# A change to a kernel

A Trainium2 kernel in raw Bass. Each change is traced through the code before it is run; then its result is given, and at the end why.

## The inputs

From the reference program:

~~~python
D_MODEL = 1024
BATCH = 1
SEQ = 256
DEPTH = 1
DELTA_HEAD_DIM = 128
DELTA_WIDTH = D_MODEL // 2
N_DELTA_HEADS = DELTA_WIDTH // DELTA_HEAD_DIM
SHORT_CONV = 5
CHUNK = 64
POOL_WINDOWS = (2, 4, 8, 16)
N_POOL_GROUPS = len(POOL_WINDOWS)
POOL_WIDTH = D_MODEL - DELTA_WIDTH
POOL_GROUP_DIM = POOL_WIDTH // N_POOL_GROUPS
MIX_WIDTH = DELTA_WIDTH + POOL_WIDTH
IN_COLS = 4 * DELTA_WIDTH + 4 * N_DELTA_HEADS + POOL_WIDTH
N_EXPERTS = 16
EC_CAPACITY = 2
EXPERT_FF = 2 * D_MODEL
RMS_EPS = 1e-6
D_MIX = D_MODEL
A_HEADS = 8
A_HEAD_DIM = 64
A_WIDTH = A_HEADS * A_HEAD_DIM
IDX_HEADS = 8
IDX_DIM = 32
TOPK_MAX = 256
B_HEADS = 4
B_KEY_DIM = 64
B_VAL_DIM = 128
B_WIDTH = B_HEADS * B_VAL_DIM
B_KEY_WIDTH = B_HEADS * B_KEY_DIM
GATE_RANK = 16
GATE_NORMALIZER = 16.0
N_BUCKETS = 32
MAX_DISTANCE = 128
D_FF = ((8 * D_MODEL + 3 * 256 - 1) // (3 * 256)) * 256
EPS = 1e-6
NEG = -1e30
D_IN = sum(SPLIT_SIZES)
_drawn_inputs = setup_inputs
def setup_inputs(seed=0):
    out = dict(first_inputs(seed))
    for name, value in second_inputs(seed + 1).items():
        if name != "x":
            out[name + "_2"] = value
    return out
def setup_inputs(seed=0):
    import zlib
    import numpy as np
    out = dict(_drawn_inputs(seed))
    spreads = {}
    factors = {'head_norm_w': 3.006,
     'b_gate_2': 8.0,
     'gla_norm_2': 6.703,
     'norm_ffn_2': 3.933,
     'norm_final_2': 8.042,
     'rel_bias_2': 5.717}
    for name, (base, spread) in spreads.items():
        noise = np.random.default_rng([zlib.crc32(name.encode()), seed]).standard_normal(out[name].shape)
        drawn = base * np.exp(spread * noise) if base else spread * noise
        out[name] = __import__('jax').numpy.asarray(drawn.astype(out[name].dtype))
    for name, factor in factors.items():
        out[name] = (out[name] * factor).astype(out[name].dtype)
    return out
~~~

## The kernel

This version passes the check below. Parts that the changes do not touch are left out, as marked.

~~~python
from contextlib import ExitStack
import math
import numpy as np
import concourse.bass as bass
from concourse import mybir
P = 128
T = 256
TT = T // P
D = 1024
DK = D // P
EPS = 1e-6
H = 4
DH = 128
W5 = H * DH
CHUNK = 64
TAPS = 5
PAD = TAPS // 2
POOL_WINDOWS = (2, 4, 8, 16)
N_EXPERTS = 16
CAP = 2 * T // N_EXPERTS
FF = 2 * D
SLOT = 4096
RING = 8
A_HEADS = 8
A_DIM = 64
IDX_HEADS = 8
IDX_DIM = 32
TOPK = min(256, T // 4)
B_DK = 64
GATE_RANK = 16
GATE_NORM = 16.0
D_FF = ((8 * D + 3 * 256 - 1) // (3 * 256)) * 256
NEG = -1e30
TAKEN = -2.0 ** 127
# ... lines 35 to 37 left out
ALU = mybir.AluOpType
ACT = mybir.ActivationFunctionType
AX = mybir.AxisListType
LEVELS = (1, 2, 4, 8, 16, 32)
# ... lines 42 to 87 left out
VEC_ROWS = (("norm_mix_w", 8), ("norm_ffn_w", 8), ("norm_mix_2", 8), ("norm_ffn_2", 8), ("pool_scale", 4),
            ("gla_norm_2", 4), ("b_gate_2", 2), ("head_norm_w", 1), ("conv_w", TAPS * 12))
VEC_AT = {}
# ... lines 91 to 94 left out
N_VEC = _at
SUMSQ = {'x': 0, 'o': 2, 'h1': 4, 'h2': 6, 'ob': 10, 'h3': 12, 'out': 14}
ROOT = {'x': 0, 'o': 1, 'h1': 3, 'h2': 5, 'ob': 7, 'h3': 9, 'out': 11}
RMS = {'x': 0, 'h1': 1, 'h2': 3, 'n2': 4, 'h3': 5}
NORMED = {'x': 0, 'h1': 2, 'n2': 4, 'h3': 6}
XT = {'x': 0, 'h1': 4, 'x2': 8, 'x3': 12}
CHAN = {'x': 0, 'h1': 4, 'x2': 8, 'x3': 12}
SLOT_LOADS = {"first": [0] * RING, "mix1": [2, 2, 2, 2, 2, 0, 0, 0], "experts": [2, 2, 2, 3, 3, 0, 1, 1]}
SLOT_LOADS["second"] = [n + 3 * N_EXPERTS // 2 for n in SLOT_LOADS["experts"]]
SLOT_LOADS["ffn"] = [n + m for n, m in zip(SLOT_LOADS["second"], (3, 3, 3, 3, 3, 2, 0, 3))]
PIECES = {'x': 0, 'mix1': 4, 'x2': 8, 'mix2': 12, 'x3': 16, 'h': 20}
class Signals(dict):
    def __getattr__(self, name):
        return self[name]
def build(nc, io, out):
    x_in = io["x"].rearrange("b (tt p) d -> (b p) tt d", p=P)
    cst_in = io["shape_consts"]
    CST_W = cst_in.shape[1]
    _, where = shape_constants()
    KEEP_W = where["invcnt"][0]
    ctx = ExitStack()
    with ctx:
        def sb(name, shape, dt=F32):
            return ctx.enter_context(nc.sbuf_tensor(name, shape, dt))
        def sb_r(name, shape):
            with nc.sbuf_tensor(name + "_r", shape, F32R) as rounded:
                pass
            return sb(name, shape), rounded
        with ExitStack() as slots:
            ring_r = [slots.enter_context(nc.sbuf_tensor(f"slot_r{s}", [P, SLOT], F32R)) for s in range(RING)]
        ring = sb("ring", [P, RING, SLOT])
        hres = sb("hres", [P, TT, D])
        chan, chan_r = sb_r("chan", [P, DK, T])
        tokm, tokm_r = sb_r("tokm", [P, TT, D])
        cst = sb("cst", [P, KEEP_W])
# ... lines 130 to 137 left out
        bank = [ctx.enter_context(nc.psum_tensor(f"bank{i}", [P, 512], F32)) for i in range(8)]
        def const(name, n=None):
            at, w = where[name]
            return cst[:, at:at + (w if n is None else n)]
        ident, ones = const("ident"), const("ones")
        used_cols = [0]
        def col(n):
            used_cols[0] += n
            assert used_cols[0] <= 264
            return cols[:, used_cols[0] - n:used_cols[0]]
# ... lines 148 to 164 left out
        def sems(names):
            S.update((n, ctx.enter_context(nc.semaphore(n))) for n in names.split())
        S = Signals()
        sems("dve_chain act_chain pool_chain")
        sems("sumsq_ready root_ready rms_ready normed_ready xT_out chan_ready")
        sems("x_in cst_in vec_in gpar_in wab_in poolw_in invcnt_in")
        slot_in = [ctx.enter_context(nc.semaphore(f"slot_in{s}")) for s in range(RING)]
        def landed(slot, when, n=1):
            return 16 * (SLOT_LOADS[when][slot] + n)
        def vec(name, i=0, n=None):
            a = VEC_AT[name] + i
            return vecT[:, a:a + (1 if n is None else n)]
        def bc(ap, shape):
            return ap.unsqueeze(len(shape) - 1).to_broadcast(shape)
        cin = work0[:, 0:12 * (T + 2 * PAD)].rearrange("p (j t) -> p j t", j=12)
        n0 = 12 * (T + 2 * PAD)
# ... lines 181 to 185 left out
        vT = ring[:, 5, 12 * T:16 * T].rearrange("p (j t) -> p j t", j=H)
        UP = T + 16
        cu = ring[:, 6, 0:4 * UP].rearrange("p (g t) -> p g t", g=4)
        sA = ring[:, 6, 4 * UP:8 * UP].rearrange("p (g t) -> p g t", g=4)
        sB = ring[:, 6, 8 * UP:12 * UP].rearrange("p (g t) -> p g t", g=4)
        invcnt = ring[:, 7, 0:4 * T].rearrange("p (g t) -> p g t", g=4)
        kT, qT = qk[:, 0], qk[:, 1]
        ktok, vtok = tokm[:, 0], tokm[:, 1]
        ktok = ktok.rearrange("p (t j d) -> p t j d", t=TT, j=H)
        vtok = vtok.rearrange("p (t j d) -> p t j d", t=TT, j=H)
        oacc = chan[:, 0:4, :].rearrange("p a (b f) -> p (a b f)", b=1).rearrange("p (t w) -> p t w", t=TT)
        state = chan[:, 4:8, :].rearrange("p a f -> p (a f)").rearrange("p (d w) -> p d w", d=2)
        def work(i):
            return work0[:, W5 * i:W5 * (i + 1)] if i < 12 else ring[:, 5, W5 * (i - 12):W5 * (i - 11)]
        KB, AB, VB, QB, UB, ZB = (0, 1), 2, (3, 4), (5, 6), (7, 0), (1, 2)
        sems("vrow_T vec_ready")
        sems("kqv_proj ab_proj u_proj z_proj kqv_evac ab_used u_evac z_ready pads_ready")
        sems("conv_done conv_act sq_ready sumsq_out norm_sqrt norm_ready norm_bc_out qk_ready beta_ready soft_act")
        sems("pool_diff pool_out poolT_ready")
        sems("tokT_out tok_ready graw_ready gcol_out gexp_in gexp_ready gcols_ready state_ready")
        sems("gbc_out prep_out dec_sub dec_exp qdec_exp egb_ready nt_ready qkT_ready pool_scaled")
        sems("lt_ready p1_out p1_copied x_out x_ready uw_out uw_ready")
        sems("w_out_done vnew_ready sp_out o_used eps_ready og_ready odT_out odT_ready mix_out h1_ready")
        cumU = (const("cum_f"), const("cum_b"))
        DEC, NT, XM, XTM, P1M, QKT, VB_, KBG, KDEC, QDEC = range(10)
        def gtile(g, which):
            return work(10 * g + which)
        def heads(ap):
            return ap.rearrange("p (h c) -> p h c", h=H)
        def level_tile(g):
            return ring[:, 7, (2 + g) * W5:(3 + g) * W5]
        def tile_of(r, g):
            return r if g == 0 else 1 - r
        def hs(h):
            return slice(h * P, (h + 1) * P)
        def x_count(r, li, g, part):
            steps = 4 * li + (g + 1 if li == len(LEVELS) - 1 else 2 * g + part + 1)
            return (4 * len(LEVELS) - 2) * r + steps
        def x_out_count(r, li, g, part):
            return x_count(r, li, g, part) - 4 * (r + 1)
        def half_of(g, j):
            return j if g == 0 else 1 - j
        def mix1_pe(pe):
# ... lines 229 to 250 left out
            for r in range(2):
                for g in range(2):
                    t, b0 = tile_of(r, g), 4 * g
                    tok = slice(t * P, (t + 1) * P)
                    if r == 1:
                        pe.wait_ge(S.o_used, 4)
                        pe.wait_ge(S.state_ready, 2 + 4)
                    for h in range(H):
# ... lines 259 to 269 left out
                for li in range(len(LEVELS)):
                    last = li == len(LEVELS) - 1
                    for g in range(2):
                        b0, lt = 4 * g, level_tile(g)
                        pe.wait_ge(S.lt_ready, 12 * r + 2 * li + g + 1)
                        if li == 0:
                            pe.wait_ge(S.egb_ready, 2 * r + g + 1)
                        else:
                            pe.wait_ge(S.x_ready, x_count(r, li - 1, g, 0))
                        for h in range(H):
                            ins = pe.matmul(bank[b0][:, hs(h)], lt[:, hs(h)], ident if li == 0 else gtile(g, XM)[:, hs(h)],
                                            start=True, stop=True)
                        ins.then_inc(S.p1_out, 1)
                    if li == 0:
                        continue
                    for g in range(2):
                        b0 = 4 * g
                        pe.wait_ge(S.p1_copied, 10 * r + 2 * (li - 1) + g + 1)
                        pe.wait_ge(S.x_ready, x_count(r, li - 1, g, 1))
                        if not last:
                            for h in range(H):
                                ins = pe.matmul(bank[b0 + 1][:, hs(h)], gtile(g, XTM)[:, hs(h)], gtile(g, P1M)[:, hs(h)],
                                          start=True, stop=True)
                            ins.then_inc(S.x_out, 1)
                        for h in range(H):
                            ins = pe.matmul(bank[b0 + 3][:, hs(h)], gtile(g, P1M)[:, hs(h)], gtile(g, XTM)[:, hs(h)],
                                            start=True, stop=True)
                        ins.then_inc(S.x_out, 1)
                for g in range(2):
                    b0 = 4 * g
                    pe.wait_ge(S.x_ready, x_count(r, len(LEVELS) - 1, g, 1))
                    pe.wait_ge(S.pool_scaled, 2 * r + g + 1)
                    pe.wait_ge(S.qkT_ready, 2 * r + g + 1)
# ... lines 303 to 305 left out
                    for h in range(H):
                        ins = pe.matmul(bank[b0][:, hs(h)], gtile(g, KBG)[:, hs(h)], gtile(g, XTM)[:, hs(h)],
                                        start=True, stop=True)
                    ins.then_inc(S.uw_out, 1)
                for j in range(2):
                    step = 2 * r + j
                    for g in range(2):
                        a = half_of(g, j) * CHUNK
                        pe.wait_ge(S.uw_ready, 2 * (2 * r + g + 1))
                        pe.wait_ge(S.state_ready, 2 + 2 * (step - 1) + g + 1 if step else 2)
                        for h in range(H):
# ... lines 317 to 352 left out
        def mix1_act(act):
# ... lines 354 to 356 left out
            for r in range(2):
# ... lines 358 to 368 left out
                for li in range(1, len(LEVELS)):
                    for g in range(2):
                        act.wait_ge(S.p1_out, 12 * r + 2 * li + g + 1)
                        act.activation(gtile(g, P1M), bank[4 * g][:, :], ACT.Copy).then_inc(S.p1_copied, 1)
                for g in range(2):
                    act.wait_ge(S.uw_out, 2 * r + g + 1)
                    act.activation(gtile(g, XM), bank[4 * g + 3][:, :], ACT.Copy).then_inc(S.uw_ready, 1)
                    act.activation(gtile(g, P1M), bank[4 * g][:, :], ACT.Copy).then_inc(S.uw_ready, 1)
                if r == 0:
                    for j in range(2):
                        for g in range(2):
                            a = half_of(g, j) * CHUNK
                            act.wait_ge(S.sp_out, 2 * j + g + 1)
                            act.activation(oacc[a:a + CHUNK, tile_of(r, g)], bank[4 * g + 2][a:a + CHUNK, :],
                                           ACT.Copy).then_inc(S.o_used, 1)
            rel_loads(act)
            for n in range(len(MIX1_SLOTS)):
# ... lines 386 to 396 left out
        def mix1_pool(pool, link):
# ... lines 398 to 400 left out
            for r in range(2):
# ... lines 402 to 407 left out
                for li, m in enumerate(LEVELS):
                    for g in range(2):
# ... lines 410 to 412 left out
                        else:
                            pool.wait_ge(S.p1_out, 12 * r + 2 * (li - 1) + g + 1)
                            if li == 1:
                                pool.wait_ge(S.x_ready, x_count(r, 0, g, 1))
                        pool.tensor_tensor(heads(level_tile(g)), heads(gtile(g, NT)), mask, ALU.mult).then_inc(S.lt_ready, 1)
                    g = (li - 1) // 2
                    t = tile_of(r, g)
# ... lines 420 to 429 left out
        def mix1_dve(dve, link):
# ... lines 431 to 442 left out
            for r in range(2):
# ... lines 444 to 456 left out
                for li in range(len(LEVELS)):
                    last = li == len(LEVELS) - 1
                    for g in range(2):
                        b0 = 4 * g
                        if li == 0:
                            dve.wait_ge(S.p1_out, 12 * r + g + 1)
                            eye = ident.unsqueeze(1).to_broadcast([P, H, P])
                            dve.tensor_tensor(heads(gtile(g, XM)), eye, heads(bank[b0][:, :]), ALU.subtract)\
                                .then_inc(S.x_ready, 1)
                            dve.tensor_tensor(heads(gtile(g, XTM)), eye, heads(level_tile(g)), ALU.subtract)\
                                .then_inc(S.x_ready, 1)
                            continue
                        dve.wait_ge(S.x_ready, x_count(r, li - 1, g, 1))
                        if not last:
                            dve.wait_ge(S.x_out, x_out_count(r, li, g, 0))
                            dve.tensor_tensor(gtile(g, XM), gtile(g, XM), bank[b0 + 1][:, :], ALU.subtract)\
                                .then_inc(S.x_ready, 1)
                        dve.wait_ge(S.x_out, x_out_count(r, li, g, 1))
                        dve.tensor_tensor(gtile(g, XTM), gtile(g, XTM), bank[b0 + 3][:, :], ALU.subtract)\
                            .then_inc(S.x_ready, 1)
                    if li in (1, 2):
                        g = li - 1
# ... lines 479 to 482 left out
                for j in range(2):
                    step = 2 * r + j
                    for g in range(2):
                        a = half_of(g, j) * CHUNK
                        dve.wait_ge(S.uw_ready, 2 * (2 * r + g + 1))
                        dve.wait_ge(S.w_out_done, 2 * step + g + 1)
                        u = gtile(g, XM)[a:a + CHUNK, :]
                        dve.tensor_tensor(u, u, bank[4 * g + 1][a:a + CHUNK, :], ALU.subtract).then_inc(S.vnew_ready, 1)
                    for g in range(2):
                        a = half_of(g, j) * CHUNK
                        dve.wait_ge(S.sp_out, 2 * step + g + 1)
                        if step < 3:
                            dve.wait_ge(S.state_ready, 2 + 2 * (step - 1) + g + 1 if step else 2)
                            for h in range(H):
                                ins = dve.scalar_tensor_tensor(state[:, g, hs(h)], state[:, g, hs(h)],
                                                               egl[:, g, half_of(g, j), h:h + 1], bank[4 * g][:, hs(h)],
                                                               ALU.mult, ALU.add)
                            ins.then_inc(S.state_ready, 1)
                        if r == 1:
                            o = oacc[a:a + CHUNK, tile_of(r, g)]
                            dve.wait_ge(S.o_used, 4)
                            dve.tensor_tensor(o, o, bank[4 * g + 2][a:a + CHUNK, :], ALU.add).then_inc(S.o_used, 1)
            for i, t in enumerate((1, 0)):
                dve.wait_ge(S.o_used, 7 + i)
                squares = work(t)
                link(dve.tensor_tensor(squares, oacc[:, t], oacc[:, t], ALU.mult))
                dve.tensor_reduce(oss[:, t], squares.rearrange("p (h d) -> p h d", d=DH), AX.X, ALU.add).then_inc(S.sumsq_ready, 1)
            for i in range(2):
                dve.wait_ge(S.a_hi, PIECES["mix1"] + i + 1)
                dve.tensor_tensor(ml1[:, 4 + 2 * i:6 + 2 * i], poolT[:, 2 * i:2 * i + 2],
                                  mh1[:, 4 + 2 * i:6 + 2 * i].bitcast(F32), ALU.subtract).then_inc(S.a_lo, 1)
            dve.wait_ge(S.z_ready, 2)
            for i, t in enumerate((1, 0)):
                dve.wait_ge(S.root_ready, ROOT["o"] + i + 1)
                link(dve.reciprocal(oss[:, t], oss[:, t]))
                for h in range(H):
                    ins = dve.scalar_tensor_tensor(oacc[:, t, hs(h)], oacc[:, t, hs(h)], oss[:, t, h:h + 1],
                                                   zs[:, t, hs(h)], ALU.mult, ALU.mult)
                ins.then_inc(S.og_ready, 1)
            for i in range(2):
                dve.wait_ge(S.odT_out, i + 1)
                dve.tensor_scalar(qk[:, 0, 2 * i:2 * i + 2].rearrange("p j t -> p (j t)"), bank[i][:, :], vec("head_norm_w"),
                                  None, ALU.mult).then_inc(S.odT_ready, 1)
            for i in range(2):
                dve.wait_ge(S.a_hi, PIECES["mix1"] + 2 + i + 1)
                dve.tensor_tensor(ml1[:, 2 * i:2 * i + 2], qk[:, 0, 2 * i:2 * i + 2],
# ... lines 529 to 543 left out
        E = N_EXPERTS
        sems("logit_out lmax_ready prob_exp prob_ready")
        sems("probT_out spread_ready idx_bc_out idx_col_out sel_ready idx_cols_ready")
        rw = wab[:, :, :]
        probs = work(0)[:, 128:128 + TT * E].rearrange("p (t e) -> p t e", t=TT)
# ... lines 549 to 567 left out
        PAIR = 2
        SPE = 12
        GB, UB2, TB, YB, SB, XB = 0, 1, 2, (3, 4), (5, 6), 7
        sems("silu_ready h_ready hTm_out hTm_ready y_ready selT_ready scat_out scat_added")
        sems("gather_out xg_ready slot_used gcols_now")
        def route_transposes(pe, t):
            for q, b in enumerate(((6, 7), (0, 1))[t]):
                pe.wait_ge(S.act_chain, 2)
                pe.wait_ge(S.h1_ready, 2 * t + q + 1)
                for k in range(4):
                    ins = pe.transpose(bank[b][:, k * P:(k + 1) * P], hres[:, t, (4 * q + k) * P:(4 * q + k + 1) * P], ident)
                ins.then_inc(S.xT_out, 1)
        def route_rows(dve, t, q):
            dve.wait_ge(S.xT_out, XT["h1"] + 2 * t + q + 1)
            dve.tensor_tensor(chan[:, 4 * q:4 * q + 4, t * P:(t + 1) * P],
                              bank[((6, 7), (0, 1))[t][q]][:, :].rearrange("p (k c) -> p k c", k=4),
                              bc(vec("norm_ffn_w", 4 * q, 4), [P, 4, P]), ALU.mult).then_inc(S.chan_ready, 1)
        def route_pe(pe):
            for t in range(TT):
                if t:
                    route_transposes(pe, t)
                for k in range(DK):
                    if k % 4 == 0:
                        pe.wait_ge(S.wab_in, 32)
                        pe.wait_ge(S.chan_ready, CHAN["h1"] + 2 * t + k // 4 + 1)
                    ins = pe.matmul(bank[2][:, t * E:(t + 1) * E], chan[:, k, t * P:(t + 1) * P], rw[:, k, :],
                                    start=(k == 0), stop=(k == DK - 1))
            ins.then_inc(S.logit_out, 1)
# ... lines 596 to 610 left out
        def pair_rows(t, k):
            return tokm[:, t, 2 * P * (k // 2):2 * P * (k // 2 + 1)].rearrange("p (c k) -> p k c", k=2)[:, k % 2]
        def gather(pe, pair):
            for k in range(DK):
                for t in range(TT):
                    ins = pe.matmul(bank[XB][:, k * PAIR * CAP:(k + 1) * PAIR * CAP], pair_rows(t, k),
                                    sel[:, t, bass.ds(pair * (PAIR * CAP), PAIR * CAP)], start=(t == 0), stop=(t == TT - 1))
            ins.then_inc(S.gather_out, 1)
# ... lines 619 to 667 left out
        def take_xg(dve, n):
            dve.wait_ge(S.gather_out, n)
            dve.tensor_tensor(xg, bank[XB][:, :].rearrange("p (k c) -> p k c", k=DK),
                              bc(pairw, [P, DK, PAIR * CAP]), ALU.mult).then_inc(S.xg_ready, 1)
        def experts_pe(pe):
            with pe.Fori(0, E // PAIR) as i:
                pe.wait_ge(S.xg_ready, i + 1)
                for a in range(PAIR):
                    for part, b in enumerate((GB, UB2)):
                        for s in range(4):
                            n = SPE * a + 4 * part + s
                            pe.wait_ge(slot_in[n % RING], 48 * i + landed(n % RING, "experts", n // RING + 1))
                            for kk in range(2):
                                for j in range(4):
                                    ins = pe.matmul(bank[b][32 * j:32 * j + 32, :], xg[:, 2 * s + kk, a * CAP:(a + 1) * CAP],
                                                    ring[:, n % RING, kk * FF + j * W5:kk * FF + (j + 1) * W5],
                                                    start=(s + kk == 0), stop=(s == 3 and kk == 1))
                            ins.then_inc(S.slot_used, 1)
                    pe.wait_ge(S.h_ready, PAIR * i + a + 1)
                    for q in range(4):
                        ins = pe.transpose(bank[TB][:, q * P:(q + 1) * P], hgu.rearrange("p (c q) -> p q c", q=4)[:, q], ident)
                    ins.then_inc(S.hTm_out, 1)
                    if a == PAIR - 1:
                        gather(pe, i + 1)
                    pe.wait_ge(S.hTm_ready, PAIR * i + a + 1)
                    for s in range(4):
                        n = SPE * a + 8 + s
                        pe.wait_ge(slot_in[n % RING], 48 * i + landed(n % RING, "experts", n // RING + 1))
                        for dh in range(2):
                            for q in range(4):
                                ins = pe.matmul(bank[YB[dh]][32 * q:32 * q + 32, :], hT[:, q * P + 32 * s:q * P + 32 * s + 32],
                                                ring[:, n % RING, q * D + dh * W5:q * D + (dh + 1) * W5],
                                                start=(s == 0), stop=(s == 3))
                        ins.then_inc(S.slot_used, 1)
                    pe.wait_ge(S.y_ready, 2 * (PAIR * i + a) + 2)
                    pe.wait_ge(S.selT_ready, PAIR * i + a + 1)
                    for t in range(TT):
                        for dh in range(2):
                            if 2 * t + dh >= 2:
                                pe.wait_ge(S.scat_added, 4 * (PAIR * i + a) + 2 * t + dh - 1)
                            pe.matmul(bank[SB[dh]][:, :], selT[:, t * P:(t + 1) * P], yo[:, dh * W5:(dh + 1) * W5],
                                      start=True, stop=True).then_inc(S.scat_out, 1)
        def experts_act(act):
            with act.Fori(0, E // PAIR) as i:
                for a in range(PAIR):
                    act.wait_ge(S.slot_used, SPE * (PAIR * i + a) + 4)
                    act.activation(sg, bank[GB][:, :], ACT.Silu).then_inc(S.silu_ready, 1)
                    act.wait_ge(S.hTm_out, PAIR * i + a + 1)
                    act.activation(hT, bank[TB][:, :], ACT.Copy).then_inc(S.hTm_ready, 1)
                    act.wait_ge(S.slot_used, SPE * (PAIR * i + a) + SPE)
                    act.wait_ge(S.selT_ready, PAIR * i + a + 1)
                    for dh in range(2):
                        act.activation(yo[:, dh * W5:(dh + 1) * W5], bank[YB[dh]][:, :], ACT.Copy, scale=gate_now)\
                            .then_inc(S.y_ready, 1)
# ... lines 722 to 741 left out
        def load_slot(sp, i, n):
            a, m = n // SPE, n % SPE
            src = (wg3, wu3, wd3)[m // 4]
            s = m % 4
            rows = 4 * P if m >= 8 else 2 * P
            flat = src.rearrange("o e r c -> (o e r) c")
            per = src.shape[2]
            first = (PAIR * i + a) * per + s * rows
            sp.dma_start(ring[:, n % RING, :].rearrange("p (k c) -> p k c", k=rows // P),
                         flat[bass.ds(first, rows), :].rearrange("(p k) c -> p k c", p=P)).then_inc(slot_in[n % RING], 16)
# ... lines 752 to 754 left out
            for n in (0, 1, 2, 5, 3, 4, 6, 7, *range(RING, PAIR * SPE)):
                if n == 5:
                    mix1_wout(sp)
                if n < RING:
                    sp.wait_ge(*freed[n])
                    if n == 5:
                        sp.wait_ge(S.vnew_ready, 8)
                        sp.wait_ge(S.state_ready, 2 + 6)
                else:
                    sp.wait_ge(S.slot_used, n - RING + 1)
                load_slot(sp, 0, n)
            with sp.Fori(1, E // PAIR) as i:
                for n in range(PAIR * SPE):
                    sp.wait_ge(S.slot_used, PAIR * SPE * i + n - RING + 1)
                    load_slot(sp, i, n)
        def mix1_wout(sp):
            mix1_freed = ((S.z_proj, 2), (S.z_proj, 2), (S.pool_out, 2), (S.p1_out, 24))
            w_out3 = io["w_out"].rearrange("o (k p) d -> (o p) k d", p=P)
            for n in range(len(MIX1_SLOTS)):
                sp.wait_ge(*mix1_freed[n])
                load_unit(sp, N_FIRST + n, w_out3[:, :, n * UC:(n + 1) * UC], DK)
            sp.dma_start(rw, io["router_w"].rearrange("o (k p) e -> (o p) k e", p=P)).then_inc(S.wab_in, 16)
        sems("small_in rel_in relrow_out relrow_stored")
        sems("kiw_ready")
        sems("proj2_out proj2_evac dots_out relu_ready relu_used mask_ready biasmask_ready")
        sems("loga_out sp_sub sp_ln cum_ready gexp2_ready qin_ready kd_ready")
        sems("qk2_out logit2_ready nmax_ready p_ready pT_out pT_ready pv_out oa_ready")
        sems("att_out att_ready kdT_out kdtok_ready ob_out st_out st_ready ob_copied ob_ready")
        sems("mixT_out mixT_ready")
        REL = P + T
        rel_rows = nc.dram_tensor("rel_rows", [A_HEADS, P, REL], F32, kind="Internal").ap()
        nf_bc = qk[:, 0].rearrange("p h t -> p (h t)")
        relb = col(A_HEADS)[0:32, :]
        bucket = work(11)[0:32, :]
        relrow = work(10)[0:A_HEADS, :]
        NS = (P, T)
        bias = (ring[:, 7, 0:A_HEADS * P].rearrange("p (h s) -> p h s", h=A_HEADS),
                ring[:, 7, A_HEADS * P:A_HEADS * (P + T)].rearrange("p (h s) -> p h s", h=A_HEADS))
        attT = ring[:, 7, 3072:4096].rearrange("p (t h s) -> p t h s", t=TT, h=4)
        qaT, kaT = qk[:, 0], qk[:, 1]
        va = zs
        vb = poolT[:, :, :].rearrange("p a t -> p (a t)").rearrange("p (t c) -> p t c", t=TT)
        og = tokm[:, 0].rearrange("p (t c) -> p t c", t=TT)
# ... lines 798 to 812 left out
        ob = work0[:, 10 * W5:12 * W5].rearrange("p (t c) -> p t c", t=TT)
        flatc = chan[:, :, :].rearrange("p a t -> p (a t)")
        eb = flatc[:, 0:512].rearrange("p (j t) -> p j t", j=2)
        kdT = flatc[:, 512:1024].rearrange("p (j t) -> p j t", j=2)
# ... lines 817 to 824 left out
        UNIT = SLOT // 2
        UC = UNIT // DK
        FB_SLOTS = 5
        MIX1_SLOTS = (3, 4, 6, 7)
        SB_SLOTS = 6
        FF_SLOTS = (5, 0, 7, 6, 1, 2, 3, 4)
# ... lines 831 to 833 left out
        def place(n):
            if n < N_FIRST:
                return n % FB_SLOTS, landed(n % FB_SLOTS, "first", n // FB_SLOTS + 1)
            if n < SECOND_FIRST:
                s = MIX1_SLOTS[n - N_FIRST]
                return s, landed(s, "mix1")
            m = n - SECOND_FIRST
            if m < N_SECOND:
                return m % SB_SLOTS, landed(m % SB_SLOTS, "second", m // SB_SLOTS + 1)
            m = n - FF_FIRST
            s = FF_SLOTS[m % RING]
            return s, landed(s, "ffn", m // RING + 1)
        def load_unit(sp, n, src, k):
            s, _ = place(n)
            sp.dma_start(ring[:, s, 0:UNIT].rearrange("p (k c) -> p k c", k=k), src).then_inc(slot_in[s], 16)
        def split_high(act, n):
            s, count = place(n)
            act.wait_ge(slot_in[s], count)
            act.activation(ring_r[s][:, UNIT:2 * UNIT], ring[:, s, 0:UNIT], ACT.Copy).then_inc(S.w_hi, 1)
        def dve_part(n):
            alone = n in (0, SECOND_FIRST) or n in range(4, SECOND_FIRST) or n in range(SECOND_FIRST + SB_SLOTS, FF_FIRST)
            return 0 if alone else UNIT // 2
        def split_low(eng, n, on_dve):
            s, _ = place(n)
            at = slice(UNIT - dve_part(n), UNIT) if on_dve else slice(0, UNIT - dve_part(n))
            eng.wait_ge(S.w_hi, n + 1)
            eng.tensor_tensor(ring_r[s][:, at], ring[:, s, at], ring_r[s][:, at.start + UNIT:at.stop + UNIT].bitcast(F32),
                              ALU.subtract).then_inc(S.w_lo_dve if on_dve else S.w_lo_pool, 1)
        def unit_parts(pe, n, k):
            s, _ = place(n)
            pe.wait_ge(S.w_lo_pool, n + 1)
            pe.wait_ge(S.w_lo_dve, sum(dve_part(i) > 0 for i in range(n + 1)))
            return [ring_r[s][:, a:a + UNIT].rearrange("p (k c) -> p k c", k=k) for a in (UNIT, 0)]
        def three(pe, out_, a, b, first=True, last=True):
            for i, (x_, y_) in enumerate(((a[0], b[0]), (a[0], b[1]), (a[1], b[0]))):
                ins = pe.matmul(out_, x_, y_, start=first and i == 0, stop=last and i == 2)
            return ins
        def rel_pe(pe):
            pe.wait_ge(S.rel_in, 32)
            pe.matmul(bank[7][0:A_HEADS, :], relb, bucket, start=True, stop=True).then_inc(S.relrow_out, 1)
        def rel_loads(act):
            act.dma_start(relb, io["rel_bias_2"]).then_inc(S.rel_in, 16)
            act.wait_ge(S.lt_ready, 24)
            act.dma_start(bucket, cst_in[0:32, where["bucket"][0]:where["bucket"][0] + 2 * T]).then_inc(S.rel_in, 16)
        def rel_rows_out(act):
            act.wait_ge(S.relrow_out, 1)
            act.activation(relrow, bank[7][0:A_HEADS, :], ACT.Copy).then_inc(S.act_chain, 1)
            act.wait_ge(S.act_chain, 2)
            act.dma_start(rel_rows, relrow[:, 0:REL].unsqueeze(1).to_broadcast([A_HEADS, P, REL])).then_inc(S.relrow_stored, 16)
        def second_small_loads(act):
            act.wait_ge(S.mix_out, 4)
            act.dma_start(nf_bc, io["norm_final_w"].rearrange("(o d) -> o d", o=1).to_broadcast([P, D])).then_inc(S.small_in, 16)
            act.dma_start(wgu[:, :], io["w_gate_up_2"].rearrange("o r c -> (o r) c")).then_inc(S.small_in, 16)
        OFF = np.cumsum([0, 512, 512, 512, 256, 32, 8, 256, 256, 512, GATE_RANK, 512])
        QA, KA, VA, QI, KI, WI, QB2, KB2, VB2, GD, OG = (int(v) for v in OFF[:-1])
        SECOND_COLS = (QI, QA, QA + UC, KA, KA + UC, QB2, KB2, VA, VA + UC, VB2, VB2 + UC, OG, OG + UC)
        SECOND_DONE = (1, 2, 3, 5, 6, 7, 8, 11, 11, 13, 13, 15, 15)
        N_SECOND = len(SECOND_COLS) + D // UC
        FIRST_COLS = [c + i * UC for c in (W5, 0, 2 * W5, 4 * W5 + 4 * H, 3 * W5) for i in range(2)]
        N_FIRST = len(FIRST_COLS)
        SECOND_FIRST = N_FIRST + len(MIX1_SLOTS)
        FF_FIRST = SECOND_FIRST + N_SECOND
# ... lines 896 to 919 left out
        def second_pe(pe):
# ... lines 921 to 930 left out
            def rows(n, b):
                w_ = unit_parts(pe, SECOND_FIRST + n, DK)
                for j in range(2):
                    for k in range(DK):
                        if n + j == 0 and k % 2 == 0:
                            pe.wait_ge(S.a_lo, PIECES["x2"] + k // 2 + 1)
                        ins = three(pe, bank[b][:, j * T:(j + 1) * T], [a[:, k, j * P:(j + 1) * P] for a in w_],
                                    (xh2[:, k, :], xl2[:, k, :]), k == 0, k == DK - 1)
                ins.then_inc(S.proj2_out, 1)
            def toks(n, b, t, half):
                w_, tok = unit_parts(pe, SECOND_FIRST + n, DK), slice(t * P, (t + 1) * P)
                for k in range(DK):
                    ins = three(pe, bank[b][:, half * UC:(half + 1) * UC], (xh2[:, k, tok], xl2[:, k, tok]),
                                [a[:, k, :] for a in w_], k == 0, k == DK - 1)
                if half:
                    ins.then_inc(S.proj2_out, 1)
# ... lines 947 to 951 left out
            for k in range(DK):
                pe.matmul(bank[5][:, 0:T], kiw[:, k, :], chan[:, k, :], start=(k == 0), stop=(k == DK - 1))
            for t in range(TT):
                for k in range(DK):
                    ins = pe.matmul(bank[5][:, T + 8 * t:T + 8 * t + IDX_HEADS], chan[:, k, t * P:(t + 1) * P],
                                    kiwi[:, k, IDX_DIM:IDX_DIM + IDX_HEADS], start=(k == 0), stop=(k == DK - 1))
            ins.then_inc(S.proj2_out, 1)
            rows(3, 0)
            rows(4, 1)
            def dots(t):
                for h in range(IDX_HEADS):
                    i = h % 4
                    ins = pe.matmul(bank[4 + i][:, (h // 4) * T:(h // 4) * T + NS[t]],
                                    qiT[32 * i:32 * i + 32, h // 4, t * P:(t + 1) * P], kiT[32 * i:32 * i + 32, 0:NS[t]],
                                    start=True, stop=True)
                ins.then_inc(S.dots_out, 1)
# ... lines 968 to 996 left out
            def qk_(u):
                t, h = units[u]
                r = 64 * (h % 2)
                if u >= 4:
                    pe.wait_ge(S.logit2_ready, u - 3)
                pe.matmul(bank[4 + u % 4][:, 0:NS[t]], qaT[r:r + 64, h // 2, t * P:(t + 1) * P], kaT[r:r + 64, h // 2, 0:NS[t]],
                          start=True, stop=True).then_inc(S.qk2_out, 1)
# ... lines 1004 to 1081 left out
        def second_act(act):
# ... lines 1083 to 1091 left out
            def evac(n, out_, in_, scale=1.0, func=ACT.Copy, signal=True):
                act.wait_ge(S.proj2_out, n)
                ins = act.activation(out_, in_, func, scale=scale)
                if signal:
                    ins.then_inc(S.proj2_evac, 1)
            def two(b):
                return bank[b][:, :].rearrange("p (j t) -> p j t", j=2)
            for i in range(4):
                act.wait_ge(S.chan_ready, CHAN["x2"] + i + 1)
                act.activation(xh2[:, 2 * i:2 * i + 2], chan[:, 2 * i:2 * i + 2], ACT.Copy).then_inc(S.a_hi, 1)
            for n in range(2, 5):
                split_high(act, SECOND_FIRST + n)
# ... lines 1104 to 1115 left out
            def relus(t, first):
                act.wait_ge(S.dots_out, first // 4 + 1)
                for i in range(4):
                    if first + i >= 2:
                        act.wait_ge(S.relu_used, first + i - 1)
                    act.activation(relu[i % 2].rearrange("p (j s) -> p j s", j=2)[:, :, 0:NS[t]], two(4 + i)[:, :, 0:NS[t]],
                                   ACT.Relu, scale=float(IDX_DIM) ** -0.5).then_inc(S.relu_ready, 1)
# ... lines 1123 to 1144 left out
            def exp(u):
                t, h = units[u]
                act.wait_ge(S.nmax_ready, u + 1)
                act.activation(logit[u % 4][:, 0:NS[t]], logit[u % 4][:, 0:NS[t]], ACT.Exp, bias=nmax[:, u % 8:u % 8 + 1],
                               accum_out=rowsum[:, t, h:h + 1]).then_inc(S.p_ready, 1)
# ... lines 1150 to 1215 left out
        def second_dve(dve, link):
# ... lines 1217 to 1330 left out
            for t in range(TT):
# ... lines 1332 to 1341 left out
                dve.reciprocal(rs[:, t:t + 1], ss[:, t:t + 1]).then_inc(S.rms_ready, 1)
        sems("ff_g_out ff_u_out ff_silu ff_h ff_down_out ff_out out_ready")
        sems("w_hi w_lo_dve w_lo_pool a_hi a_lo")
        FB = 2
        NFT = D_FF // P
        NG = NFT // FB
        nf2_bc = poolT[:, :, :].rearrange("p a t -> p (a t)")
        def ftile(i, n=1, rounded=False):
            return (work0_r if rounded else work0)[:, W5 * i:W5 * (i + n)]
        def h_full(g):
            return ftile(2 + g % 2).rearrange("p (f t) -> p f t", f=FB)
        def h_high(g):
            return ftile(g % 2, 1, True).rearrange("p (f t) -> p f t", f=FB)
        def h_low(g):
            return ftile(2 + g % 2, 1, True).rearrange("p (f t) -> p f t", f=FB)
# ... lines 1357 to 1362 left out
        UNIT_OF = {u: m for m, u in enumerate(ff_units)}
        def split_after(g):
            return [m for m in range(3 * g + 4, 3 * g + 7) if m < len(ff_units)]
        def unit_used(eng, m):
            kind, g = ff_units[m]
            if kind == "d":
                eng.wait_ge(S.ff_down_out, g + 1)
            else:
                eng.wait_ge(S.ff_g_out if kind == "g" else S.ff_u_out, FB * (g + 1))
        def ff_load(sp, m):
            kind, g = ff_units[m]
            if kind == "d":
                src = io["w_ffn_down_2"].rearrange("o r c -> (o r) c")[FB * P * g:FB * P * (g + 1), :]\
                    .rearrange("(k p) c -> p k c", p=P)
            else:
                w_ = io["w_ffn_gate_2" if kind == "g" else "w_ffn_up_2"]
                src = w_.rearrange("o (k p) c -> (o p) k c", p=P)[:, :, FB * P * g:FB * P * (g + 1)]
            load_unit(sp, FF_FIRST + m, src, FB if kind == "d" else DK)
        def ff_sync(sp):
            freed = ((S.proj2_out, 15), (S.proj2_out, 15), (S.ob_out, 4)) + 5 * ((S.mix_out, 8),)
            for m in range(len(ff_units)):
                if m < 8:
                    sp.wait_ge(*freed[m])
                    if m == 2:
                        sp.wait_ge(S.biasmask_ready, len(units))
                else:
                    unit_used(sp, m - 8)
                ff_load(sp, m)
                if m == 7:
                    sp.dma_start(nf2_bc, io["norm_final_2"].rearrange("(o d) -> o d", o=1).to_broadcast([P, D]))\
                        .then_inc(S.small_in, 16)
            for t in range(TT):
                sp.wait_ge(S.out_ready, t + 1)
                sp.dma_start(out.rearrange("b (tt p) d -> (b p) tt d", p=P)[:, t], hres[:, t]).then_inc(S.out_done, 16)
            sp.wait_ge(S.out_done, 32)
        def ff_pe(pe):
            pe.wait_ge(S.mixT_ready, 4)
            for t in range(TT):
                pe.wait_ge(S.normed_ready, NORMED["h3"] + t + 1)
                for i in range(4):
                    for k in (2 * i, 2 * i + 1):
                        ins = pe.transpose(bank[4 + i][:, (k % 2) * T + t * P:(k % 2) * T + (t + 1) * P],
                                           tokm[:, t, k * P:(k + 1) * P], ident)
                    if t == TT - 1:
                        ins.then_inc(S.xT_out, 1)
            def unit(kind, g):
                return unit_parts(pe, FF_FIRST + UNIT_OF[(kind, g)], FB if kind == "d" else DK)
            def down(g):
                wh, wl = unit("d", g)
                pe.wait_ge(S.a_lo, PIECES["h"] + FB * (g + 1))
                hh, hl = h_high(g), h_low(g)
                last = g == NG - 1
                for f in range(FB):
                    for t in range(TT):
                        tok = slice(t * P, (t + 1) * P)
                        for i, (a, b) in enumerate(((hh, wh), (hh, wl), (hl, wh))):
                            for half in range(2):
                                ins = pe.matmul(bank[2 * t + half][:, :], a[:, f, tok], b[:, f, half * W5:(half + 1) * W5],
                                                start=(g == 0 and f == 0 and i == 0), stop=(last and f == FB - 1 and i == 2))
                                if last and f == FB - 1 and i == 2:
                                    ins.then_inc(S.ff_out, 1)
                if not last:
                    ins.then_inc(S.ff_down_out, 1)
            for g in range(NG):
                gate, up = unit("g", g), unit("u", g)
                for f in range(FB):
                    u = FB * g + f
                    if u >= 2:
                        pe.wait_ge(S.ff_h, u - 1)
                    cols_ = slice(f * P, (f + 1) * P)
                    for b, (wh, wl), done in ((4, gate, S.ff_g_out), (6, up, S.ff_u_out)):
                        for k in range(DK):
                            if u == 0 and b == 4 and k % 2 == 0:
                                pe.wait_ge(S.a_lo, PIECES["x3"] + k // 2 + 1)
                            ins = three(pe, bank[b + u % 2][:, 0:T], (wh[:, k, cols_], wl[:, k, cols_]),
                                        (xh[:, k, :], chan_r[:, k, :]), k == 0, k == DK - 1)
                        ins.then_inc(done, 1)
                if g:
                    down(g - 1)
            down(NG - 1)
        def ff_act(act):
# ... lines 1444 to 1448 left out
            for i in range(4):
                act.wait_ge(S.chan_ready, CHAN["x3"] + i + 1)
                act.activation(xh[:, 2 * i:2 * i + 2], chan[:, 2 * i:2 * i + 2], ACT.Copy).then_inc(S.a_hi, 1)
            split_high(act, FF_FIRST + 3)
            for u in range(NFT):
# ... lines 1454 to 1467 left out
        def ff_pool(pool):
            for m in range(len(ff_units)):
                split_low(pool, FF_FIRST + m, False)
# ... lines 1471 to 1497 left out
        def sync_rest(sp):
            experts_sync(sp)
            second_sync(sp)
            ff_sync(sp)
        def act_rest(act):
            mix1_act(act)
            route_act(act)
            second_small_loads(act)
            act.wait_ge(S.relrow_stored, 16)
            experts_act(act)
            second_act(act)
            ff_act(act)
        def pool_rest(pool, link):
            mix1_pool(pool, link)
            second_pool(pool, link)
            ff_pool(pool)
        def dve_rest(dve, link):
            mix1_dve(dve, link)
            route_dve(dve, link)
            experts_dve(dve, link)
            second_dve(dve, link)
            ff_dve(dve, link)
        def pe_rest(pe):
            mix1_pe(pe)
            route_pe(pe)
            experts_pe(pe)
            second_pe(pe)
            ff_pe(pe)
        sems("out_done")
        block = ctx.enter_context(nc.Block())
        w_in3 = io["w_in"].rearrange("o (k p) c -> (o p) k c", p=P)
        @block.sync
        def _(sp):
            sp.dma_start(hres[:, :, :], x_in).then_inc(S.x_in, 16)
            sp.wait_ge(S.x_in, 16)
            for n, c0 in enumerate(FIRST_COLS):
                if n >= FB_SLOTS:
                    sp.wait_ge(S.kqv_proj, n - FB_SLOTS + 1)
                load_unit(sp, n, w_in3[:, :, c0:c0 + UC], DK)
                if n == 1:
                    sp.dma_start(wab[:, :, :], w_in3[:, :, 4 * W5:4 * W5 + 4 * H]).then_inc(S.wab_in, 16)
                    sp.dma_start(poolw, io["pool_w"].rearrange("o g c d -> (o c) g d")).then_inc(S.poolw_in, 16)
                    sp.dma_start(invcnt, cst_in[:, KEEP_W:KEEP_W + 4 * T].rearrange("p (g t) -> p g t", g=4)).then_inc(S.invcnt_in, 16)
            sync_rest(sp)
        @block.scalar
        def _(act):
            for name, rows in VEC_ROWS:
                src = io[name]
                if name == "conv_w":
                    src = src.rearrange("o k (j c) -> (o k j) c", c=P)
# ... lines 1548 to 1561 left out
            for i in range(4):
                act.wait_ge(S.chan_ready, i + 1)
                act.activation(xh1[:, 2 * i:2 * i + 2], chan[:, 2 * i:2 * i + 2], ACT.Copy).then_inc(S.a_hi, 1)
            for n in range(1, 4):
                split_high(act, n)
# ... lines 1567 to 1623 left out
            def link(ins):
                n[0] += 1
                ins.then_inc(S.pool_chain, 1)
                pool.wait_ge(S.pool_chain, n[0])
# ... lines 1628 to 1642 left out
        def _(dve):
            n = [0]
            def link(ins):
                n[0] += 1
                ins.then_inc(S.dve_chain, 1)
                dve.wait_ge(S.dve_chain, n[0])
            dve.wait_ge(S.x_in, 16)
            for t in range(TT):
                dve.tensor_tensor_reduce(chan[:, 4 * t:4 * t + 4, :].rearrange("p a b -> p (a b)"), hres[:, t], hres[:, t],
                                         1.0, 0.0, ALU.mult, ALU.add, ss[:, t:t + 1]).then_inc(S.sumsq_ready, 1)
            dve.wait_ge(S.root_ready, 1)
# ... lines 1654 to 1704 left out
            def unit(a, which, scale):
                for i in range(2):
                    dve.wait_ge(S.norm_bc_out, 2 * a + i + 1)
                    part = which[:, 2 * i:2 * i + 2].rearrange("p j t -> p (j t)")
                    dve.scalar_tensor_tensor(part, bank[3 + 2 * a + i][:, :], scale, part, ALU.mult, ALU.mult)\
                        .then_inc(S.qk_ready, 1)
# ... lines 1711 to 1727 left out
            def rows(n, banks, signal):
                for i, b in enumerate(banks):
                    w_ = unit_parts(pe, n + i, DK)
                    for j in range(2):
                        for k in range(DK):
                            if n + i + j == 0 and k % 2 == 0:
                                pe.wait_ge(S.a_lo, PIECES["x"] + k // 2 + 1)
                            ins = three(pe, bank[b][:, j * T:(j + 1) * T], [a[:, k, j * P:(j + 1) * P] for a in w_],
                                        (xh1[:, k, :], xl1[:, k, :]), k == 0, k == DK - 1)
                    ins.then_inc(signal, 1)
# ... lines 1738 to 1788 left out
_INS = ["x", "norm_mix_w", "w_in", "conv_w", "a_log_fwd", "dt_bias_fwd", "a_log_bwd", "dt_bias_bwd", "head_norm_w",
# ... lines 1790 to 1792 left out
def kernel(**inputs):
# ... lines 1794 to 1799 left out
    for name in _INS:
        a = _np.ascontiguousarray(inputs[name])
        arrays[f"in_{name}"] = a
        io[name] = nc.dram_tensor(f"in_{name}", a.shape, _mybir.dt.from_np(a.dtype), kind="ExternalInput").ap()
    table, _ = shape_constants()
    arrays["in_shape_consts"] = table
    io["shape_consts"] = nc.dram_tensor("in_shape_consts", table.shape, _mybir.dt.float32, kind="ExternalInput").ap()
    out = nc.dram_tensor("out_dram", (1, T, D), _mybir.dt.float32, kind="ExternalOutput").ap()
# ... lines 1808 to 1811 left out
~~~

## The check

Each version is built for the chip and then run in the instruction-level simulator with its race detector on. The run must end, and the outputs must be finite and agree with the reference within bounds. A version can fail by a data race, a semaphore race, a deadlock, NaN or inf, wrong values, a read of memory that it has not written, or a refusal by the build. The simulator fills memory that was never written with NaN and refuses most reads of bytes that still belong to an earlier tile.

## Change 1, to the kernel above

~~~diff
--- before.py
+++ after.py
@@ -204,7 +204,7 @@
         sems("pool_diff pool_out poolT_ready")
         sems("tokT_out tok_ready graw_ready gcol_out gexp_in gexp_ready gcols_ready state_ready")
         sems("gbc_out prep_out dec_sub dec_exp qdec_exp egb_ready nt_ready qkT_ready pool_scaled")
-        sems("lt_ready p1_out p1_copied x_out x_ready uw_out uw_ready")
+        sems("out_done lt_ready p1_out p1_copied x_out x_ready uw_out uw_ready")
         sems("w_out_done vnew_ready sp_out o_used eps_ready og_ready odT_out odT_ready mix_out h1_ready")
         cumU = (const("cum_f"), const("cum_b"))
         DEC, NT, XM, XTM, P1M, QKT, VB_, KBG, KDEC, QDEC = range(10)
@@ -773,6 +773,10 @@
             for n in range(len(MIX1_SLOTS)):
                 sp.wait_ge(*mix1_freed[n])
                 load_unit(sp, N_FIRST + n, w_out3[:, :, n * UC:(n + 1) * UC], DK)
+            dbg = nc.dram_tensor("dbg", [P, DK * T], F32, kind="Internal").ap()
+            sp.wait_ge(S.o_used, 8)
+            sp.dma_start(dbg, chan[:, :, :].rearrange("p a b -> p (a b)")).then_inc(S.out_done, 16)
+            sp.wait_ge(S.out_done, 16)
             sp.dma_start(rw, io["router_w"].rearrange("o (k p) e -> (o p) k e", p=P)).then_inc(S.wab_in, 16)
         sems("small_in rel_in relrow_out relrow_stored")
         sems("kiw_ready")
@@ -1394,7 +1398,7 @@
             for t in range(TT):
                 sp.wait_ge(S.out_ready, t + 1)
                 sp.dma_start(out.rearrange("b (tt p) d -> (b p) tt d", p=P)[:, t], hres[:, t]).then_inc(S.out_done, 16)
-            sp.wait_ge(S.out_done, 32)
+            sp.wait_ge(S.out_done, 48)
         def ff_pe(pe):
             pe.wait_ge(S.mixT_ready, 4)
             for t in range(TT):
@@ -1523,7 +1527,6 @@
             experts_pe(pe)
             second_pe(pe)
             ff_pe(pe)
-        sems("out_done")
         block = ctx.enter_context(nc.Block())
         w_in3 = io["w_in"].rearrange("o (k p) c -> (o p) k c", p=P)
         @block.sync
~~~

### Trace

1. The hunks in order.
   - Hunk 1 creates `out_done` earlier, in the list with `lt_ready`.
   - Hunk 2, in `mix1_wout`, adds a DRAM tensor `dbg` [128, 2048] fp32, a wait `o_used >= 8`, a DMA from all of `chan` to `dbg` adding 16 to `out_done`, and a wait for 16. This stands between the `w_out` loads and the router load.
   - Hunk 3 raises the last wait from 32 to 48.
   - Hunk 4 removes the old `sems("out_done")`.

2. Is the name defined once and before use? `sems` fills `S`, and the queue bodies run after both the old and the new places. One creation remains, so the semaphore count does not grow.

3. Do the counts on `out_done` agree? The debug DMA gives 16, and SP waits for 16 before it goes on. The two stores in `ff_sync` then bring 32 and 48, and the last wait is 48. The Trainium skill's DMA page says that only the full increment shows that all data landed. The first wait sees one DMA alone, and the last needs all three complete, so there is no ambiguity here.

4. Is the DMA legal? `chan` is [128, 8, 256], so its flattened row is 2048 fp32, or 8 KiB, equal to a row of `dbg`. The source is SBUF and the target DRAM, with dim 0 as partitions. 128 rows of that length are nowhere near a descriptor limit.

5. Can SP hang at `o_used >= 8`? In r = 0 ACT adds one for each of 2 × 2 evacuations, making 4. In r = 1 DVE adds one for each of 2 × 2 accumulations, making 8. Those need `sp_out` for steps 0 to 3. The first-layer units are loaded before `sync_rest`, and the `w_out` units precede the new wait. The later `rw` load serves the router through `wab_in >= 32`, after mix1. No printed line makes `o_used` depend on something SP issues afterwards. The hang question closes.

6. Are the bytes written by then? `oacc = chan[:, 0:4, :]` holds four half-tiles from ACT covering both t values, then the four DVE adds. `state = chan[:, 4:8, :]` is updated for steps 0, 1 and 2 (`step < 3`), and those DVE updates precede the `sp_out` of step 3 through `state_ready`. The eighth `o_used` increment follows that `sp_out`, so the writes before the dump are ordered with it.

7. Who writes `chan` after `o_used` reaches 8? In `mix1_dve`, after the loop, DVE waits `o_used >= 7 + i`, squares into `work(t)`, reduces, then waits `a_hi`, `z_ready` and `root_ready`. It then runs `dve.scalar_tensor_tensor(oacc[:, t, hs(h)], oacc[:, t, hs(h)], ..., zs[:, t, hs(h)], ...)`. That is an in-place write of `chan[:, 0:4]`: for t = 1 first, four heads of 128 columns, then for t = 0.

8. Does any of those waits imply that the debug DMA finished? `root_ready` follows DVE's own `sumsq_ready`. `z_ready` follows the z projection, whose units 8 and 9 were loaded long before. `a_hi` at `PIECES["mix1"] + i + 1` counts ACT pieces. The DMA's only signal is `out_done`, and the only waits on it, 16 and 48, are on SP. The body of the root work is partly left out in ACT, but the diff touches no line there and adds no `out_done` wait anywhere off SP.

9. Could order come indirectly, through SP's next signals? After its wait SP loads `rw` (`wab_in`) and then slot 5 and later. `wab_in >= 32` is waited for in `route_pe`, after mix1's output work. The gating write comes before that and consumes none of those loads. The read and the write therefore have no path between them: both start from `o_used = 8` and run apart, the DMA moving 1 MiB over several microseconds.

10. Later writes: `route_rows` writes `chan[:, 4q:4q+4, ...]` after `xT_out`, likewise with no printed dependence on `out_done`. That is a second exposed place, met later. The final stores of `hres` are unaffected.

11. Values: the dump feeds nothing, so a late read would corrupt only `dbg`, not `out`. Wrong output is not the forecast. The fault met first is the unordered SBUF read of `oacc` by the dump against DVE's in-place gating, present on every schedule since no semaphore joins them. A race detector should report it.

Verdict before the run: it fails with a data race (chance of passing: 4 in 100).

### Result

The version failed with a data race.

~~~text
RaceCondition: Single-core race (core 0)
WRITE(chan) without proper synchronization with prior op READ(chan) that updates out_done to 16, but this WRITE only waited on out_done >= 0. The prior op is SDMA packets on HWDGE queue of SP (qSPDynamicHW) engines 0,1,2,3,4,5,6,7,8,9,10,11,12,13,14,15 (#21 on engine 0).
Prior Instruction I-87 :  SP DMACopy wait:S[o_used]>=8 out=[dt.float32@dbg_set:[[2048, 128], [1, 2048]]] in=[dt.float32@chan_set:[[2048, 128], [1, 2048]]] queue=qSPDynamicHW mode=Copy oob_is_err=True cce_op=AluOpType.bypass single_packet=False ant_dge_precooked=True  update:S[out_done]+=16
Current Instruction I-1821 : DVE TensorScalarPtr wait:S[dve_chain]>=78 out=[dt.float32@chan_set+512:[[2048, 128], [1, 128]]] in=[dt.float32@chan_set+512:[[2048, 128], [1, 128]], dt.float32@cols_set+185:[[264, 128], [1, 1]], dt.float32@zs_set+512:[[1024, 128], [1, 128]]] op0=AluOpType.mult reverse0=False op1=AluOpType.mult reverse1=False apply_transpose=False is_tensor_scalar_addr=False is_scalar_tensor_tensor=True is_tensor_tensor_scan=False negate_second_output=False 
~~~

## Trying a fix

Step 7 found it: I-1821, the DVE gating write at `chan`+512, is the t = 1, head 0 write to `oacc`. It "only waited on out_done >= 0", while I-87, the dump, reads `chan` and brings `out_done` to 16. DVE needs that wait itself.

~~~diff
--- before.py
+++ after.py
@@ -508,4 +508,5 @@
                 link(dve.tensor_tensor(squares, oacc[:, t], oacc[:, t], ALU.mult))
                 dve.tensor_reduce(oss[:, t], squares.rearrange("p (h d) -> p h d", d=DH), AX.X, ALU.add).then_inc(S.sumsq_ready, 1)
+            dve.wait_ge(S.out_done, 16)
             for i in range(2):
                 dve.wait_ge(S.a_hi, PIECES["mix1"] + i + 1)
~~~

DVE now holds until the full 16, so the gating and, by DVE order, `route_rows` follow the dump. The store increments come after SP's own wait for 16, hence after the counted ones, so the new wait is safe against them. The main risk is a deadlock: `o_used` reaches 8 before the wait, but the left-out `freed` entries for slots 0 to 2 must not need the gating. They likely name projection signals. Chance of passing: 91 in 100.

The patched version passed the check.

The pass confirms that DVE's wait for `out_done` 16 orders the gating after the dump and deadlocks nothing in the simulator; the patched version was not run on a chip. It cures the fault and keeps the dump. The two `ml1` subtractions are held too; whether they need it rests on left-out lines. That the `freed` entries name projection signals was a guess, still unshown.

## Why change 1 failed

A write must be ordered after a read of the same bytes still in flight on another queue. That is the rule of the message; the Trainium skill's architecture overview also calls unsynchronised concurrent access to one memory a real hazard.

Before the change no DMA in the printed lines read `chan` at this point, and DVE's waits for `o_used` 7 and 8 ordered the gating after the accumulations.

On a chip `dbg` could mix gated with ungated values; nothing printed reads `dbg`, so `out` would stay right (not run).

The trace in hindsight. The forecast was right. Steps 7 to 9 decided it: they name the in-place gating, t = 1 first, and the missing wait.

Step 10 is false in part: `route_rows` has "no printed dependence on `out_done`". For t = 1 it has one: SP issues the `rw` load only after `out_done` reaches 16, PE waits `wab_in` 32 in the t = 0 matmuls, and only then issues `route_transposes(pe, 1)`, which `route_rows` awaits through `xT_out`. The t = 0 writes stay exposed on the printed lines; the patched version orders both on DVE.

Step 8's `root_ready`, `z_ready` and `a_hi` claims rest partly on left-out lines. The patched version's pass settles the hang question of step 5 in the simulator.

To carry over. When a debug DMA reads a live SBUF buffer, check every later write of those bytes, on every engine and queue: a completion wait on the issuing queue alone does not hold back a write issued elsewhere, unless a later signal carries it there.
